# A change to a kernel

A Trainium2 kernel in Tile. Each change is traced through the code before it is run; then its result is given, and at the end why.

## The inputs

From the reference program:

~~~python
D_MODEL = 1024
BATCH = 1
SEQ = 256
DEPTH = 1
HEAD_DIM = 64
N_HEADS_MOBA = 8
N_HEADS_SB = 8
MOBA_WIDTH = N_HEADS_MOBA * HEAD_DIM
SB_WIDTH = N_HEADS_SB * HEAD_DIM
N_BRANCHES = 2
IN_WIDTH = 3 * MOBA_WIDTH + 3 * SB_WIDTH + N_BRANCHES * D_MODEL
MOBA_BLOCK = 256
MOBA_TOPK = 3
MOBA_Q_CHUNK = 16
SB_Q_BLOCK = 128
D_FF = 2816
CONV_WIDTH = 3
REL_BUCKETS = 32
REL_MAX_DIST = 128
NORM_EPS = 1e-6
NEG_INF = -1e30
kernel_name = 'hybrid_moba_stickbreaking_convffn_block'
_drawn_inputs = setup_inputs
def setup_inputs(seed: int = 0) -> dict:
    key = jax.random.key(seed)
    ks = jax.random.split(key, 16)
    f32 = jnp.float32
    nrm = lambda k, shp, sc: jax.random.normal(k, shp, f32) * sc
    return {
        'x': nrm(ks[0], (BATCH, SEQ, D_MODEL), 1.0),
        'c': nrm(ks[1], (BATCH, D_MODEL), 1.0),
        'w_ada': nrm(ks[2], (DEPTH, D_MODEL, 6 * D_MODEL), D_MODEL ** -0.5),
        'b_ada': nrm(ks[3], (DEPTH, 6 * D_MODEL), 0.02),
        'g_mix': 1.0 + nrm(ks[4], (DEPTH, D_MODEL), 0.05),
        'w_in': nrm(ks[5], (DEPTH, D_MODEL, IN_WIDTH), D_MODEL ** -0.5),
        'w_br_moba': nrm(ks[6], (DEPTH, MOBA_WIDTH, D_MODEL), MOBA_WIDTH ** -0.5),
        'w_br_sb': nrm(ks[7], (DEPTH, SB_WIDTH, D_MODEL), SB_WIDTH ** -0.5),
        'w_out': nrm(ks[8], (DEPTH, D_MODEL, D_MODEL), D_MODEL ** -0.5),
        'rel_bias': nrm(ks[9], (N_HEADS_MOBA, REL_BUCKETS), 0.5),
        'g_ffn': 1.0 + nrm(ks[10], (DEPTH, D_MODEL), 0.05),
        'w_up': nrm(ks[11], (DEPTH, D_MODEL, 2 * D_FF), D_MODEL ** -0.5),
        'w_conv': nrm(ks[12], (DEPTH, CONV_WIDTH, 2 * D_FF), CONV_WIDTH ** -0.5),
        'b_conv': nrm(ks[13], (DEPTH, 2 * D_FF), 0.02),
        'w_down': nrm(ks[14], (DEPTH, D_FF, D_MODEL), D_FF ** -0.5),
        'g_final': 1.0 + nrm(ks[15], (D_MODEL,), 0.05),
    }
def setup_inputs(seed=0):
    import zlib
    import numpy as np
    out = dict(_drawn_inputs(seed))
    spreads = {}
    factors = {'b_conv': 4.883}
    for name, (base, spread) in spreads.items():
        noise = np.random.default_rng([zlib.crc32(name.encode()), seed]).standard_normal(out[name].shape)
        drawn = base * np.exp(spread * noise) if base else spread * noise
        out[name] = __import__('jax').numpy.asarray(drawn.astype(out[name].dtype))
    for name, factor in factors.items():
        out[name] = (out[name] * factor).astype(out[name].dtype)
    return out
~~~

## The kernel

This version passes the check below. Parts that the changes do not touch are left out, as marked.

~~~python
import math
from contextlib import ExitStack
import concourse.bass as bass
import concourse.tile as tile
from concourse import mybir
from concourse.masks import make_identity
from concourse._compat import with_exitstack
F32 = mybir.dt.float32
F32R = mybir.dt.float32r
AF = mybir.ActivationFunctionType
ALU = mybir.AluOpType
AX = mybir.AxisListType
PSUM = bass.MemoryType.PSUM
DRAM = bass.MemoryType.DRAM
P = 128
D = 1024
KT = D // P
S = 256
NT = S // P
HD = 64
NH = 8
HW = NH * HD
NHP = NH // 2
DFF = 2816
NF = DFF // P
BUCKETS = 32
MAXD = 128
EPS = 1e-6
NEG = -1e30
def bucket_ranges():
    half = BUCKETS // 2
    def bucket(n):
        if n < half:
            return n
        v = half + int(math.log(n / half) / math.log(MAXD / half) * (BUCKETS - half) + 1e-9)
        return min(v, BUCKETS - 1)
# ... lines 37 to 43 left out
def block_kernel(ctx: ExitStack, tc: tile.TileContext, x, c, w_ada, b_ada, g_mix, w_in, w_br_moba,
# ... lines 45 to 48 left out
    w_ada, w_in, w_up, w_down, w_out = w_ada[0], w_in[0], w_up[0], w_down[0], w_out[0]
# ... lines 50 to 52 left out
    const = ctx.enter_context(tc.tile_pool(name="const", bufs=1))
    rawp = ctx.enter_context(tc.tile_pool(name="rawp", bufs=3))
    whp = ctx.enter_context(tc.tile_pool(name="whp", bufs=6))
    wlp = ctx.enter_context(tc.tile_pool(name="wlp", bufs=6))
    adap = ctx.enter_context(tc.tile_pool(name="adap", bufs=2))
    small = ctx.enter_context(tc.tile_pool(name="small", bufs=2))
    mm = ctx.enter_context(tc.tile_pool(name="mm", bufs=3, space=PSUM))
    pp = ctx.enter_context(tc.tile_pool(name="pp", bufs=1, space=PSUM))
    sm = ctx.enter_context(tc.tile_pool(name="sm", bufs=4, space=PSUM))
    dram = ctx.enter_context(tc.tile_pool(name="dram", bufs=1, space=DRAM))
    att_scope = ExitStack()
    att = att_scope.enter_context(tc.tile_pool(name="att", bufs=1))
    aw = att_scope.enter_context(tc.tile_pool(name="aw", bufs=1))
    def bank(pool, name):
        return pool.tile([P, 512], F32, tag="bank", name=name)
    def slot(tag, shape, dtype, name):
        return const.tile(shape, dtype, tag=tag, name=name)
    cr = const.tile([KT, P], F32, name="cr")
# ... lines 71 to 77 left out
    ones = const.tile([P, P], F32, name="ones")
    nc.vector.memset(ones, 1.0)
    neghalf = const.tile([P, 1], F32, name="neghalf")
    nc.vector.memset(neghalf, -0.5)
    ident = const.tile([P, P], F32, name="ident")
    nc.gpsimd.affine_select(ident, ones, pattern=[[1, P]], base=0, channel_multiplier=-1,
                            compare_op=ALU.is_equal, fill=0.0)
    ca = const.tile([P, KT], F32, name="ca")
    ce = const.tile([P, KT], F32, name="ce")
# ... lines 87 to 93 left out
    def warm_up(n):
        for _ in range(n):
            nc.tensor.matmul(warm[:, 0:P], ones, ident, start=True, stop=True)
    warm_up(24)
    def rstd_of(ss, name):
        ms = small.tile([P, 1], F32, tag="ms", name=f"ms_{name}")
        if ss.shape[1] == 2:
            nc.vector.tensor_add(ms, ss[:, 0:1], ss[:, 1:2])
            nc.vector.tensor_scalar(ms, ms, 1.0 / D, EPS, op0=ALU.mult, op1=ALU.add)
        else:
            nc.vector.tensor_scalar(ms, ss, 1.0 / D, EPS, op0=ALU.mult, op1=ALU.add)
        r = small.tile([P, 1], F32, tag="rstd", name=f"rstd_{name}")
        nc.gpsimd.tensor_tensor(r, ms, neghalf, op=ALU.pow)
        return r
    def raw_tile(name):
        return rawp.tile([P, 2048], F32, tag="raw", name=f"raw_{name}")
    def split(t, a, n, name, lo=None):
        wh = whp.tile([P, 1024], F32R, tag="wh", name=f"wh_{name}")
        wl = wlp.tile([P, 1024], F32R, tag="wl", name=f"wl_{name}")
        nc.scalar.copy(wh[:, :n], t[:, a:a + n])
        (lo or nc.vector).tensor_sub(wl[:, :n], t[:, a:a + n], wh[:, :n].bitcast(F32))
        return wh, wl
    def hilo(hi, lo, src_, scale=None):
        if scale is None:
            nc.scalar.copy(hi, src_)
            nc.vector.tensor_sub(lo, src_, hi.bitcast(F32))
        else:
            nc.scalar.activation(hi, src_, AF.Copy, scale=scale)
            nc.vector.scalar_tensor_tensor(lo, src_, scale, hi.bitcast(F32), op0=ALU.mult,
                                           op1=ALU.subtract)
    def tiles(*ts):
        def at(k):
            for t in ts:
                if k < t.shape[1]:
                    return t[:, k, :]
                k -= t.shape[1]
        return at
    def mm3(ps, xh, xl, k, t, wh, wl, c0, first, last):
        sl = slice(t * P, (t + 1) * P)
        n = ps.shape[-1]
        for i, (sx, w) in enumerate(((xh, wh), (xh, wl), (xl, wh))):
            nc.tensor.matmul(ps, sx(k)[:, sl], w[:, c0:c0 + n], start=first and i == 0, stop=last and i == 2)
    LOOK, PAIRS, RAWS = 2, 6, 3
    class Stage:
        def __init__(self, nm, kts, loader, xh, xl, finish, fm=False):
            self.nm, self.kts, self.loader = nm, kts, loader
            self.xh, self.xl, self.finish = xh, xl, finish
            self.fm = fm
            self.ps = [None] * NT
    class Stream:
        def __init__(self):
            self.units, self.raws = [], []
            self.banks, self.four = 0, False
            self.loaded = self.split_ = 0
            self.left, self.w = {}, {}
            self.events = 0
            self.on_pool = ()
        def add(self, st):
            first = len(self.units)
            for k0 in range(0, st.kts, 4):
                n = min(4, st.kts - k0)
                self.raws.append((st, k0, n, len(self.units)))
                for kk in range(0, n, 2):
                    self.left[len(self.units)] = NT
                    self.units.append((st, k0 + kk, len(self.raws) - 1, kk))
            return range(first, len(self.units))
# ... lines 160 to 175 left out
        def raw_done(self):
            return self.units[self.split_][2] if self.split_ < len(self.units) else len(self.raws)
        def bank(self, name):
            self.banks += self.four
            return bank(pp if self.four and self.banks % 4 == 0 else mm, name)
# ... lines 181 to 196 left out
        def mm_fm(self, u, w):
# ... lines 198 to 202 left out
            def product(n, f):
                kk, sx, wi = prods[n]
                nc.tensor.matmul(st.ps[f // 2][:, f % 2 * S:(f % 2 + 1) * S],
                                 wi[:, kk * 512 + f * P:kk * 512 + (f + 1) * P], sx(k0 + kk),
                                 start=first and n == 0 and f % 2 == 0, stop=last and n == 5 and f % 2 == 1)
            for half in range(2):
                if first:
                    st.ps[half] = self.bank(f"ps_{st.nm}_{half}")
                if first or last:
                    for n in range(6):
                        for f in (2 * half, 2 * half + 1):
                            product(n, f)
                else:
                    for n in range(3 * half, 3 * half + 3):
                        for f in range(4):
                            product(n, f)
                self.left[u] -= 1
                if last:
                    tasks.append([0, st.finish(None, (half, st.ps[half]))])
                self.events += 1
                tick()
    pin = tc.keep_in_program_order
    tasks = []
    def tick():
        for task in list(tasks):
            task[0] -= 1
            if task[0] < 0:
                try:
                    task[0] = (next(task[1]) or 1) - 1
                except StopIteration:
                    tasks.remove(task)
    def drain():
        while tasks:
            tick()
    def spawn(gen, delay=0):
        tasks.append([delay, gen])
    stream = Stream()
    def together(us):
        for u in us:
            for t in (None,) if stream.units[u][0].fm else range(NT):
                stream.mm(t, u)
    def staggered(us, lag):
        us = list(us)
        for i in range(len(us) + lag):
            if i >= lag:
                stream.mm(1, us[i - lag])
            if i < len(us):
                stream.mm(0, us[i])
    def columns(wv, c0):
        def loader(dst, k0, n):
            nc.sync.dma_start(dst, wv[k0 * P:(k0 + n) * P, c0:c0 + 512].rearrange("(k p) f -> p k f", p=P))
        return loader
    def norm1(t):
        sq = slot(f"xn{t}", [P, D], F32, f"sq{t}")
        ss = small.tile([P, 1], F32, tag="ss1", name=f"ss1_{t}")
        nc.scalar.activation(sq, xs[t], AF.Square, accum_out=ss)
        r = rstd_of(ss, f"n1_{t}")
        nc.vector.tensor_scalar(xs[t][:, :S], xs[t][:, :S], r, None, op0=ALU.mult)
        return r
    hh = slot("hh", [P, KT, S], F32R, "hh")
    hl = slot("hl", [P, KT, S], F32R, "hl")
    rrow = slot("row2", [NH, 512], F32, "rrow")
    rdram = dram.tile([NH, 512], F32, name="rdram")
    trif = slot("trif", [P, P], F32, "trif")
    def bias_rows():
        nc.gpsimd.memset(rrow, NEG)
        for b, (n0, n1) in bucket_ranges().items():
            n = n1 - n0 + 1
            nc.gpsimd.tensor_copy(rrow[:, 255 - n1:256 - n0], rb[:, b:b + 1].to_broadcast([NH, n]))
        nc.gpsimd.dma_start(rdram, rrow)
        nc.gpsimd.affine_select(trif, ones, pattern=[[-1, P]], base=0, channel_multiplier=1,
                                compare_op=ALU.is_ge, fill=0.0)
    def bias_load():
        nc.gpsimd.dma_start(toep, bass.AP(tensor=rdram.tensor, offset=rdram.offset,
                                          ap=[[1, P], [512, NH], [1, S]]))
        yield 1
    onesr = const.tile([P, P], F32R, name="onesr")
    tri = const.tile([P, P], F32R, name="tri")
    toep = att.tile([P, NH, S], F32, tag="gb", name="toep")
    QA, KA, VA, QB, KB, VB, GA, GB = 0, 512, 1024, 1536, 2048, 2560, 3072, 4096
    M = [8, 0, 0, 0, 0, 0, 0, 0]
    KV, KV0 = [4, 4, 5, 6, 7, 7, 7, 7], [5, 4]
    psqk = [bank(mm if i else pp, f"pA{i}") for i in range(4)]
    psv = [bank(sm, f"pV{t}") for t in range(NT)]
    def ada_slot(j):
        if j % 3 == 2:
            return att.tile([P, 2048], F32, tag="qk01", name=f"ada{j}")
        return slot(("h2h", "h2l")[j % 3], [P, 2048], F32, f"ada{j}")
    def ada_load(j):
        raw = ada_slot(j)
        for i in range(2):
            nc.sync.dma_start(raw[:, i * D:(i + 1) * D].rearrange("p (k f) -> p k f", f=P),
                              w_ada[:, i * D + j * P:i * D + (j + 1) * P].rearrange("(k p) f -> p k f", p=P))
        return raw.rearrange("p (i k f) -> p i k f", i=2, f=P)
    def win_load(j):
        raw = raw_tile(f"wA{j}")
        nc.sync.dma_start(raw[:, :1536], w_in[j * P:(j + 1) * P, QA:QA + 1536])
        return raw
    def kv(j, i):
        return KV0[i] if j == 0 else KV[j]
    def ada_mac(j, wk, acc=None, parts=slice(0, 2)):
        if acc is None:
            acc = small.tile([P, 2, P], F32, tag="acc0", name=f"acc0_{j}")
        a = acc[:, parts, :]
        for k in range(kv(j, parts.start)):
            if k == 0:
                nc.vector.tensor_scalar(a, wk[:, parts, 0, :], ca[:, 0:1], None, op0=ALU.mult)
            else:
                nc.vector.scalar_tensor_tensor(a, wk[:, parts, k, :], ca[:, k:k + 1], a, op0=ALU.mult, op1=ALU.add)
        return acc
    def transposes(j, ps, ts=range(NT)):
        for t in ts:
            nc.tensor.transpose(ps[:, t * P:(t + 1) * P], xs[t][:, j * P:(j + 1) * P], ident)
    def sums(j, ps, wk):
        for i in range(2):
            for k in range(kv(j, i), KT):
                nc.tensor.matmul(ps[:, S + i:S + i + 1], wk[:, i, k, :], ca[:, k:k + 1],
                                 start=i == 0 and k == kv(j, 0), stop=False)
    def acc_sums(j, ps, acc, parts=(0, 1)):
        for i in parts:
            nc.tensor.matmul(ps[:, S + i:S + i + 1], acc[:, i, :], ones[:, 0:1], start=False, stop=i == 1)
    def products(j, wp):
        def qk(n, f):
            nc.tensor.matmul(psqk[f // 2][:, f % 2 * S:(f % 2 + 1) * S], wp[0][n == 2][:, f * P:(f + 1) * P],
                             (hh, hl, hh)[n][:, j, :], start=j == 0 and n == 0 and f % 2 == 0,
                             stop=j == KT - 1 and n == 2 and f % 2 == 1)
        def v(n, t):
            nc.tensor.matmul(psv[t], (hh, hl, hh)[n][:, j, t * P:(t + 1) * P], wp[1][n == 2][:, 0:512],
                             start=j == 0 and n == 0, stop=j == KT - 1 and n == 2)
        if j == KT - 1:
            for b in (0, 2, 1, 3):
                for n in range(3):
                    for f in (2 * b, 2 * b + 1):
                        qk(n, f)
                        yield
            for t in range(NT):
                for n in range(3):
                    v(n, t)
                    yield
            return
        for n in range(3):
            for f in range(KT):
                qk(n, f)
                yield
            for t in range(NT):
                v(n, t)
                yield
    def run(gen, n=None):
        while n is None or n > 0:
            if next(gen, gen) is gen:
                return
            n = None if n is None else n - 1
    def modulated(j, ps):
        ab = small.tile([P, 2], F32, tag="ab", name=f"ab_{j}")
        nc.vector.tensor_scalar(ab[:, 0:1], ps[:, S + 1:S + 2], b1[:, 8 + j:9 + j], gmix[:, j:j + 1],
                                op0=ALU.add, op1=ALU.mult)
        nc.vector.tensor_scalar(ab[:, 1:2], ps[:, S:S + 1], vc[:, j:j + 1], None, op0=ALU.add)
        hf = small.tile([P, 512], F32, tag="hf", name=f"hf_{j}", bufs=3)[:, :S]
        nc.scalar.activation(hf, ps[:, :S], AF.Identity, bias=ab[:, 1:2], scale=ab[:, 0:1])
        nc.scalar.copy(hh[:, j, :], hf)
        return hf
    wks = {0: ada_load(0)}
    vr = const.tile([108, P], F32, name="vr")
    for a, e, v in ((0, 48, b_ada), (48, 56, g_mix), (56, 64, g_ffn), (64, 108, b_conv)):
        nc.sync.dma_start(vr[a:e], v.rearrange("o (r p) -> (o r) p", p=P))
    rb = const.tile([NH, BUCKETS], F32, name="rb")
# ... lines 369 to 379 left out
    vc = const.tile([P, 108], F32, name="vc")
    nc.scalar.copy(vc, vps[:, :108])
    b1 = const.tile([P, 48], F32, name="b1")
# ... lines 383 to 386 left out
    def w_hi(j):
        wh = whp.tile([P, 1024], F32R, tag="wh", name=f"whA{j}"), whp.tile([P, 1024], F32R, tag="wh", name=f"whB{j}")
        for i, a, n in ((0, 0, 512), (0, 512, 512), (1, 0, 512)) if j == 0 else ((0, 0, 1024), (1, 0, 512)):
            nc.scalar.copy(wh[i][:, a:a + n], wws[j][:, i * 1024 + a:i * 1024 + a + n])
            yield wh
    def w_lo(j, wh):
        wl = wlp.tile([P, 1024], F32R, tag="wl", name=f"wlA{j}"), wlp.tile([P, 1024], F32R, tag="wl", name=f"wlB{j}")
        def piece(eng, i, a, n):
            eng.tensor_sub(wl[i][:, a:a + n], wws[j][:, i * 1024 + a:i * 1024 + a + n], wh[i][:, a:a + n].bitcast(F32))
        piece(nc.gpsimd, 1, 0, 512)
        return [(wh[i], wl[i]) for i in range(2)], [lambda: piece(nc.vector, 0, 0, 1024)]
    def h_lo(j, hf):
        (nc.gpsimd if j > 1 else nc.vector).tensor_sub(hl[:, j, :], hf, hh[:, j, :].bitcast(F32))
    def load_on(j):
        if j + 3 < KT:
            wks[j + 3] = ada_load(j + 3)
        if j + 2 < KT:
            wws[j + 2] = win_load(j + 2)
    ps = bank(sm, "h1_0")
# ... lines 406 to 414 left out
    for j in range(KT):
# ... lines 416 to 418 left out
        wp, fill = w_lo(j, wh)
# ... lines 420 to 435 left out
        if j == 3:
            nc.scalar.copy(onesr, ones)
            nc.scalar.copy(tri, trif)
        tick()
    start.close()
    drain()
    def tokens(tp, n, back):
        tp = tp[:, 0:n * P].rearrange("p (a b) -> p a b", a=n)
        return tp[:, :, ::-1] if back else tp
    class QK:
        def __init__(self):
            self.q, self.k = {}, {}
        def place(self, tile_, at, what, pairs, ps, back=False):
            for i, hp in enumerate(pairs):
                getattr(self, what)[hp] = tile_[:, at + i, :], tile_[:, KT // 2 + at + i, :]
            n = len(pairs)
            hilo(*(tile_[:, m:m + n, :].rearrange("p a (b c) -> p (a b) c", c=P) for m in (at, KT // 2 + at)),
                 tokens(ps, 2 * n, back), 0.125 if what == "q" else None)
            yield 1
    def v_operand(nm):
        vh = att.tile([P, NT, HW], F32R, tag="vh", name=f"{nm}h")
        vl = att.tile([P, NT, HW], F32R, tag="vl", name=f"{nm}l")
        def put(t, ps):
            hilo(vh[:, t, :], vl[:, t, :], ps)
            yield 1
        return vh, vl, put
    def pv(ph, pl, vh, vl, hp, oh, ol, nm):
        po = bank(pp, f"po_{nm}")
        o = po.rearrange("p (h s) -> p h s", h=2)
        cols = slice(hp * P, (hp + 1) * P)
        seq = ((vh, ph), (vh, pl), (vl, ph))
        for i, (v, p_) in enumerate(seq):
            nc.tensor.matmul(o, v[:, 0, cols], p_[:, :, 0:S], start=i == 0, stop=False)
# ... lines 469 to 471 left out
        for h in range(2):
            rows = slice(h * HD, (h + 1) * HD)
            hilo(oh[rows, hp, :], ol[rows, hp, :], po[rows, h * S:(h + 1) * S])
    def pair_scores(kind, hp, qk, blocks, nm):
        (qh, ql), (kh, kl) = qk.q[hp], qk.k[hp]
        ps = [bank(sm, f"{nm}_{2 * hp + e}") for e in range(2)]
        for q, k, cs in blocks:
            for i, (q_, k_) in enumerate(((qh, kh), (qh, kl), (ql, kh))):
                for e in range(2):
                    rows = slice(e * HD, (e + 1) * HD)
                    a, b = (q_[rows, q], k_[rows, k]) if kind == "q" else (k_[rows, k], q_[rows, q])
                    nc.tensor.matmul(ps[e][:, cs], a, b, start=i == 0, stop=i == 2)
        return ps
    W = S + P
    parts = (slice(0, S), slice(S, W))
    def pair_tile(tag, nm, dtype=F32):
        return aw.tile([P, 2, W], dtype, tag=tag, name=nm, bufs=2 if tag in ("zs", "ph") else 1)
    def moba_pair(hp, qk, v, oh, ol):
        ps = pair_scores("q", hp, qk, ((slice(P, S), slice(0, S), parts[0]), (slice(0, P), slice(0, P), parts[1])), "s")
        yield 2
        sb = pair_tile("zs", f"sb_{hp}")
        mx = small.tile([P, 4], F32, tag="mx", name=f"mx_{hp}")
        su = small.tile([P, 4], F32, tag="su", name=f"su_{hp}")
        each = [(e, i, cs, slice(2 * e + i, 2 * e + i + 1)) for e in range(2) for i, cs in enumerate(parts)]
        for e, i, cs, m in each:
            nc.vector.tensor_tensor_reduce(sb[:, e, cs], ps[e][:, cs], toep[:, 2 * hp + e, i * P:S], 1.0, NEG, ALU.add,
                                           ALU.max, mx[:, m])
        nc.vector.tensor_scalar(mx, mx, -1.0, None, op0=ALU.mult)
        yield 2
        for e, i, cs, m in each:
            nc.scalar.activation(sb[:, e, cs], sb[:, e, cs], AF.Exp, bias=mx[:, m], accum_out=su[:, m])
        yield 3
        nc.vector.reciprocal(su, su)
        for e, i, cs, m in each:
            nc.gpsimd.tensor_scalar(sb[:, e, cs], sb[:, e, cs], su[:, m], 1.0, op0=ALU.mult, op1=ALU.mult)
        yield 2
        ph, pl = pair_tile("ph", f"ph_{hp}", F32R), pair_tile("pl", f"pl_{hp}", F32R)
        tps = []
        for e in range(2):
            tp = bank(sm, f"pt_{hp}{e}")
            for i, c0 in enumerate((S, 0, P)):
                nc.tensor.transpose(tp[:, i * P:(i + 1) * P], sb[:, e, c0:c0 + P], ident)
            back = tokens(tp, 3, True)
            hi, lo = (x_[:, e, :].rearrange("p (a b) -> p a b", a=3) for x_ in (ph, pl))
            nc.scalar.copy(hi, back)
            tps.append((hi, lo, back))
        yield 2
        for hi, lo, back in tps:
            nc.vector.tensor_sub(lo, back, hi.bitcast(F32))
        yield 2
        heads_done.extend((hp, hp))
        yield from pv(ph, pl, v[0], v[1], hp, oh, ol, f"m{hp}")
    def past(t):
        d = t.rearrange("p e (a b) -> p e a b", b=P)
        for e in range(2):
            x_ = d[:, e, 0:3:2, :]
            nc.gpsimd.affine_select(x_, x_, pattern=[[0, 2], [1, P]], base=0, channel_multiplier=-1,
                                    compare_op=ALU.is_gt, fill=0.0)
    def stick_pair(hp, qk, v, oh, ol):
        z = pair_scores("k", hp, qk, ((slice(0, S), slice(0, P), parts[0]), (slice(P, S), slice(P, S), parts[1])), "z")
        yield 1
        zs = pair_tile("zs", f"zs_{hp}")
        for e in range(2):
            nc.scalar.copy(zs[:, e, :], z[e][:, 0:W])
        t = pair_tile("t", f"t_{hp}")
        nc.scalar.activation(t, zs, AF.Abs)
        nc.scalar.activation(t, t, AF.Exp, scale=-1.0)
        nc.scalar.activation(t, t, AF.Ln, bias=1.0)
        yield 4
        nc.vector.scalar_tensor_tensor(t, zs, 0.0, t, op0=ALU.max, op1=ALU.add)
        past(t)
        kh_, kl_ = pair_tile("kh", f"lkh_{hp}", F32R), pair_tile("kl", f"lkl_{hp}", F32R)
        nc.gpsimd.tensor_scalar(kh_, t, 1.0, 1.0, op0=ALU.mult, op1=ALU.mult)
        yield 3
        nc.vector.tensor_sub(kl_, t, kh_.bitcast(F32))
        yield 3
        cu = [bank(sm, f"cu_{2 * hp + e}")[:, 0:W] for e in range(2)]
        for e in range(2):
            for i, r in enumerate((kl_, kh_)):
                nc.tensor.matmul(cu[e], tri, r[:, e, :], start=i == 0, stop=False)
                nc.tensor.matmul(cu[e][:, P:S], onesr, r[:, e, S:W], start=False, stop=i == 1)
        yield 2
        for e in range(2):
            nc.vector.tensor_sub(zs[:, e, :], zs[:, e, :], cu[e])
        nc.scalar.activation(zs, zs, AF.Exp)
        past(zs)
        ph, pl = pair_tile("ph", f"ah_{hp}", F32R), pair_tile("pl", f"al_{hp}", F32R)
        nc.gpsimd.tensor_scalar(ph, zs, 1.0, 1.0, op0=ALU.mult, op1=ALU.mult)
        yield 4
        nc.vector.tensor_sub(pl, zs, ph.bitcast(F32))
        yield 2
        heads_done.extend((hp, hp))
        yield from pv(ph, pl, v[0], v[1], hp, oh, ol, f"s{hp}")
    def heads(kind, qk, v, oh, ol, starts):
        for hp in range(NHP):
            while stream.events < starts[hp]:
                yield 1
            spawn(kind(hp, qk, v, oh, ol))
    def acc_tile(nm):
        return slot("row2", [P, D], F32, f"acc_{nm}") if nm != "gtf" else ffn.tile([P, D], F32, name="acc_gtf")
    def ada_part(base, nm, starts):
        acc = acc_tile(nm)
        w = []
        def mac(k):
            if k == 0:
                nc.vector.tensor_scalar(acc, w[k], ca[:, 0:1], None, op0=ALU.mult)
            else:
                nc.vector.scalar_tensor_tensor(acc, w[k], ca[:, k:k + 1], acc, op0=ALU.mult, op1=ALU.add)
        for k in range(KT):
            while stream.events < starts[k]:
                yield 1
            w.append(adap.tile([P, D], F32, tag="ada", name=f"ada_{nm}{k}"))
            pin(nc.sync.dma_start(w[k], w_ada[k * P:(k + 1) * P, base:base + D]))
            if k:
                mac(k - 1)
# ... lines 587 to 589 left out
    def bcast_part(base, nm, g, starts, halves):
        nc.gpsimd.dma_start(g[0:1, :], b_ada[:, base:base + D])
        acc = yield from ada_part(base, nm, starts)
        nc.vector.tensor_add(acc[0:1, :], acc[0:1, :], g[0:1, :])
        if halves:
            parts = [adap.tile([P, D], F32R, tag="ada", name=f"bc_{nm}{i}") for i in range(2)]
            hilo(parts[0], parts[1], acc)
        yield 1
        for i in range(2):
            ps = bank(sm, f"bc_{nm}{i}")
            if not halves:
                nc.tensor.matmul(ps, ones, acc[:, i * 512:(i + 1) * 512], start=True, stop=True)
            for n, part in enumerate(parts if halves else ()):
                nc.tensor.matmul(ps, onesr, part[:, i * 512:(i + 1) * 512], start=n == 0, stop=n == 1)
            nc.scalar.copy(g[:, i * 512:(i + 1) * 512], ps)
            yield 1
    gt_m = slot("row1", [P, D], F32, "gt_m")
    ab2 = const.tile([P, 2, KT], F32, name="ab2")
    def modulation(starts):
        yield from bcast_part(2 * D, "gtm", gt_m, starts[0:KT], False)
        for i, nm in enumerate(("shf", "scf")):
            acc = yield from ada_part((3 + i) * D, nm, starts[(i + 1) * KT:])
            yield 3
            ps = bank(sm, f"ps_{nm}")
            for j in range(KT):
                nc.tensor.matmul(ps[:, j:j + 1], acc[:, j * P:(j + 1) * P], ones[:, 0:1], start=True, stop=True)
            if i == 0:
                nc.vector.tensor_add(ab2[:, 1, :], ps[:, :KT], vc[:, 24:32])
            else:
                nc.vector.tensor_add(ab2[:, 0, :], ps[:, :KT], b1[:, 32:40])
                nc.vector.tensor_mul(ab2[:, 0, :], ab2[:, 0, :], gffn)
            yield 1
    gates, done = {}, []
    def gate_put(i):
        def put(t, ps):
            g = i // 2
            if g not in gates:
                gates[g] = att.tile([P, NT, D], F32, tag=("ga", "gb")[g], name=f"gate{g}")
            nc.scalar.copy(gates[g][:, t, i % 2 * 512:(i % 2 + 1) * 512], ps)
            done.append((i, t))
            yield 1
        return put
    def sigmoids():
        while len(heads_done) < 2 * NHP:
            yield 1
        for g in range(2):
            for t in range(NT):
                while (2 * g + 1, t) not in done:
                    yield 1
                pin(nc.scalar.activation(gates[g][:, t, :], gates[g][:, t, :], AF.Sigmoid))
    heads_done = []
    qka, qkb = QK(), QK()
    va, vb = v_operand("va"), None
    ta = [slot(s_, [P, KT, S], F32R, f"{x_}a") for x_, s_ in (("q", "h2h"), ("k", "h2l"))]
    for i in range(2):
        spawn(qka.place(ta[0], 2 * i, "q", (2 * i, 2 * i + 1), psqk[i], True))
        spawn(qka.place(ta[1], 2 * i, "k", (2 * i, 2 * i + 1), psqk[2 + i]))
    for t in range(NT):
        spawn(va[2](t, psv[t]), 2)
    oah, oal = (slot(f"x{i}", [P, NHP, S], F32R, f"oa{i}") for i in range(2))
    obh, obl = (slot(f"xn{i}", [P, NHP, S], F32R, f"ob{i}") for i in range(2))
    def pairs_loader(p0):
        def loader(dst, k0, n):
            for i, c0 in enumerate((QB, KB)):
                nc.sync.dma_start(dst[:, :, i * 256:(i + 1) * 256],
                                  w_in[k0 * P:(k0 + n) * P, c0 + p0 * P:c0 + p0 * P + 256]
                                  .rearrange("(k p) f -> p k f", p=P))
        return loader
    tb = {}
    def pairs_put(p0):
        def put(t, ps):
            if p0 not in tb:
                tb[p0] = (att.tile([P, KT, S], F32R, tag="qk01", name="qk01") if p0 == 0
                          else slot("h2h", [P, KT, S], F32R, "qk23"))
            i, ps = ps
            yield from qkb.place(tb[p0], 2 * i, "qk"[i], (p0, p0 + 1), ps)
        return put
    vbs = []
    def vb_put(t, ps):
        if not vbs:
            vbs.extend(v_operand("vb"))
        yield from vbs[2](t, ps)
    def gate_stage(i):
        return Stage(f"gate{i}", KT, columns(w_in, GA + i * 512), tiles(hh), tiles(hl), gate_put(i))
    front = [Stage("qkb0", KT, pairs_loader(0), tiles(hh), tiles(hl), pairs_put(0), fm=True), gate_stage(0),
             Stage("qkb2", KT, pairs_loader(2), tiles(hh), tiles(hl), pairs_put(2), fm=True),
             Stage("vb", KT, columns(w_in, VB), tiles(hh), tiles(hl), vb_put)] + [gate_stage(i) for i in (1, 2, 3)]
    units = [stream.add(st) for st in front]
    zh = slot("hh", [P, KT, S], F32R, "zh")
    zl = slot("hl", [P, KT, S], F32R, "zl")
    def ya_put(i):
        def put(t, ps):
            g = gates[0][:, t, i * 512:(i + 1) * 512]
            nc.vector.tensor_mul(g, g, ps)
            yield 3
        return put
    def yb_put(i):
        def put(t, ps):
            g0, g1 = (gates[g][:, t, i * 512:(i + 1) * 512] for g in range(2))
            nc.vector.tensor_mul(g1, g1, ps)
            nc.vector.tensor_add(g0, g0, g1)
            if i == 1 and t == 1:
                for tt in range(NT):
                    xr[tt] = slot(f"x{tt}", [P, D], F32, f"xr{tt}")
                    nc.sync.dma_start(xr[tt], x[tt * P:(tt + 1) * P, :])
            yield 3
            tp = bank(sm, f"zt{t}{i}")
            for a in range(4):
                nc.tensor.transpose(tp[:, a * P:(a + 1) * P], g0[:, a * P:(a + 1) * P], ident)
            s4 = slice(4 * i, 4 * i + 4)
            tsl = slice(t * P, (t + 1) * P)
            hilo(zh[:, s4, tsl], zl[:, s4, tsl], tp.rearrange("p (a b) -> p a b", a=4))
        return put
    xr, xn = [None] * NT, [None] * NT
    ss2 = [small.tile([P, 2], F32, tag="ss2", name=f"ss2_{t}") for t in range(NT)]
    h2 = []
    def residual(t, ps, sl, row, ss, e):
        nc.vector.tensor_mul(e, ps, row[:, sl])
        nc.vector.tensor_add(xr[t][:, sl], xr[t][:, sl], e)
        nc.scalar.activation(e, xr[t][:, sl], AF.Square, accum_out=ss)
    def out_put(i):
        def put(t, ps):
            with tc.high_priority(offset=0):
                if i == 0:
                    xn[t] = slot(f"xn{t}", [P, D], F32, f"xn{t}")
                sl = slice(i * 512, (i + 1) * 512)
                residual(t, ps, sl, gt_m, ss2[t][:, i:i + 1], xn[t][:, sl])
            if i == 0:
                return
            if not h2:
                h2.extend(slot(n, [P, KT, S], F32R, f"{n}_") for n in ("h2h", "h2l"))
            with tc.high_priority(offset=200):
                r = rstd_of(ss2[t], f"n2_{t}")
                for half in range(2):
                    sl = slice(half * 512, (half + 1) * 512)
                    nc.vector.tensor_scalar(xn[t][:, sl], xr[t][:, sl], r, None, op0=ALU.mult)
            yield 2
            tsl = slice(t * P, (t + 1) * P)
            tp = []
            for half in range(2):
                tp.append(bank(sm, f"h2t{t}{half}"))
                for a in range(4):
                    j = half * 4 + a
                    with tc.high_priority(offset=400):
                        nc.tensor.transpose(tp[half][:, a * P:(a + 1) * P], xn[t][:, j * P:(j + 1) * P], ident)
            for half in range(2):
                with tc.high_priority(offset=0):
                    hf = small.tile([P, 4, P], F32, tag="hf", name=f"h2f{t}{half}", bufs=3)
                    for a in range(4):
                        j = half * 4 + a
                        s_ = tp[half][:, a * P:(a + 1) * P]
                        if a % 2:
                            nc.vector.tensor_scalar(hf[:, a, :], s_, ab2[:, 0, j:j + 1], ab2[:, 1, j:j + 1],
                                                    op0=ALU.mult, op1=ALU.add)
                        else:
                            nc.scalar.activation(hf[:, a, :], s_, AF.Identity, bias=ab2[:, 1, j:j + 1],
                                                 scale=ab2[:, 0, j:j + 1])
                    s4 = slice(half * 4, half * 4 + 4)
                    hilo(h2[0][:, s4, tsl], h2[1][:, s4, tsl], hf)
        return put
    def h2_at(i):
        return lambda k: h2[i][:, k, :]
    y_units = [stream.add(Stage(f"ya{i}", NHP, columns(w_br_moba, i * 512), tiles(oah), tiles(oal), ya_put(i)))
               for i in range(2)]
    y_units += [stream.add(Stage(f"yb{i}", NHP, columns(w_br_sb, i * 512), tiles(obh), tiles(obl), yb_put(i)))
                for i in range(2)]
    out_units = [stream.add(Stage(f"out{i}", KT, columns(w_out, i * 512), tiles(zh), tiles(zl), out_put(i)))
                 for i in range(2)]
    def up_loader(g):
        def loader(dst, k0, n):
            for part in range(2):
                c0 = part * DFF + g * 256
                nc.sync.dma_start(dst[:, :, part * 256:(part + 1) * 256],
                                  w_up[k0 * P:(k0 + n) * P, c0:c0 + 256].rearrange("(k p) f -> p k f", p=P))
        return loader
    def up_put(g):
        ue, cv = [None] * NT, [None] * 2
        def put(t, ps):
            if t is not None:
                ue[t] = ffn.tile([P, 512], F32, tag="ue", name=f"ue{g}_{t}", bufs=2)
                nc.scalar.copy(ue[t], ps)
                if t == 0:
                    return
                yield 1
            for part in range(2) if t is not None else ps[:1]:
                cv[part] = ct = ffn.tile([P, 2, S], F32, tag="cv", name=f"cv{g}{part}", bufs=4)
                if t is None:
                    tp = ps[1]
                else:
                    tp = bank(sm, f"ut{g}{part}")
                    for b in range(2):
                        for tt in range(NT):
                            nc.tensor.transpose(tp[:, b * S + tt * P:b * S + (tt + 1) * P],
                                                ue[tt][:, part * 256 + b * P:part * 256 + (b + 1) * P], ident)
                for b in range(2):
                    fb = part * NF + 2 * g + b
                    nc.scalar.activation(ct[:, b, :], tp[:, b * S:(b + 1) * S], AF.Identity,
                                         bias=bconv[:, fb:fb + 1], scale=wc[:, 88 + fb:89 + fb])
                yield 1 if t is None else 6
                for b in range(2):
                    fb = part * NF + 2 * g + b
                    for d in (1, 2):
                        nc.vector.scalar_tensor_tensor(ct[:, b, d:], tp[:, b * S:(b + 1) * S - d],
                                                       wc[:, (2 - d) * 44 + fb:(2 - d) * 44 + fb + 1], ct[:, b, d:],
                                                       op0=ALU.mult, op1=ALU.add)
                if part == 0:
                    if t is None:
                        return
                    yield 1
            nc.scalar.activation(cv[1], cv[1], AF.Gelu_apprx_tanh)
            yield 1
            nc.vector.tensor_mul(cv[0], cv[0], cv[1])
            i, k = (0, 2 * g) if 2 * g < KT else (1, 2 * g - KT)
            nc.scalar.copy(ah[i][:, k:k + 2, :], cv[0])
            yield 1
            nc.vector.tensor_sub(al[i][:, k:k + 2, :], cv[0], ah[i][:, k:k + 2, :].bitcast(F32))
        return put
    def stacked(ts):
        def at(k):
            return ts[0][:, k, :] if k < KT else ts[1][:, k - KT, :]
        return at
    ah, al, ss3 = [], [], []
    up_units = [stream.add(Stage(f"up{g}", KT, up_loader(g), h2_at(0), h2_at(1), up_put(g), fm=g > 0))
                for g in range(NF // 2)]
    def down_put(i):
        def put(t, ps):
            n = len(down_parts[i])
            for a, w in down_parts[i]:
                col = pre[t][1]
                e = small.tile([P, 512], F32, tag="hf", name=f"fy{t}{a}", bufs=3)[:, :w]
                residual(t, ps[:, a - i * 512:a - i * 512 + w], slice(a, a + w), gt_f, ss3[t][:, col:col + 1], e)
                first = col == 0
                pre[t][1] += 1
                if first:
                    pre[t][2] = small.tile([P, 3], F32, tag="msx", name=f"ms3_{t}")
                ms = pre[t][2][:, col:col + 1]
                nc.vector.tensor_scalar(ms, ss3[t][:, col:col + 1], 1.0 / D, EPS if first else pre[t][0],
                                        op0=ALU.mult, op1=ALU.add)
                pre[t][0] = ms
            if i == 0:
                yo[t] = slot(f"xn{t}", [P, D], F32, f"yo{t}")
                nc.vector.tensor_mul(yo[t][:, 0:512], xr[t][:, 0:512], gfin[:, 0:512])
                return
            rs = small.tile([P, 1], F32, tag="rstd", name=f"rstd_n3_{t}")
            nc.gpsimd.tensor_tensor(rs, pre[t][0], neghalf, op=ALU.pow)
            nc.scalar.mul(yo[t][:, 0:512], yo[t][:, 0:512], rs)
            nc.sync.dma_start(out[t * P:(t + 1) * P, 0:512], yo[t][:, 0:512])
            nc.vector.scalar_tensor_tensor(yo[t][:, 512:], xr[t][:, 512:], rs, gfin[:, 512:], op0=ALU.mult,
                                           op1=ALU.mult)
            nc.scalar.dma_start(out[t * P:(t + 1) * P, 512:], yo[t][:, 512:])
            yield 1
        return put
    pre = [[None, 0, None] for _ in range(NT)]
    down_parts = [[(0, 512)], [(512, 256), (768, 256)]]
    yo = [None] * NT
    down_units = [stream.add(Stage(f"down{i}", NF, columns(w_down, i * 512), stacked(ah), stacked(al), down_put(i)))
                  for i in range(2)]
    stream.on_pool = up_units[0][0:2]
    spawn(modulation([3 + int(2.5 * i) for i in range(3 * KT)]))
    spawn(heads(moba_pair, qka, va, oah, oal, [5 + 5 * hp for hp in range(NHP)]))
    spawn(heads(stick_pair, qkb, vbs, obh, obl, [25 + 5 * hp for hp in range(NHP)]))
    spawn(sigmoids())
    for us in units:
        together(us)
    together([u for us in y_units[:2] for u in us])
    staggered([u for us in y_units[2:] for u in us], 6)
    stream.four = True
    staggered([u for us in out_units for u in us], 4)
    att_scope.close()
    ffn = ctx.enter_context(tc.tile_pool(name="ffn", bufs=1))
    wcr = [slot("trif", [88, P], F32, "wcr0"), slot("wcr1", [44, P], F32, "wcr1")]
    wcf = w_conv.rearrange("k (r p) -> (k r) p", p=P)
    nc.gpsimd.dma_start(wcr[0], wcf[0:88])
    nc.gpsimd.dma_start(wcr[1], wcf[88:132])
    for l_, n in ((ah, "hh"), (al, "hl")):
        l_.append(slot(n, [P, KT, S], F32R, f"{n}_a0"))
        l_.append(ffn.tile([P, NF - KT, S], F32R, name=f"{n}_a1"))
    staggered(up_units[0], 4)
# ... lines 868 to 870 left out
    wc = const.tile([P, 132], F32, name="wc")
    nc.vector.tensor_copy(wc, wps[:, 0:132])
    gt_f = slot("row2", [P, D], F32, "gt_f")
    e0 = stream.events
    spawn(bcast_part(5 * D, "gtf", gt_f, [e0 + 6 * i for i in range(KT)], True))
    for us in up_units[1:]:
        together(us)
    gfin = slot("row1", [P, D], F32, "gfin")
    nc.gpsimd.dma_start(gfin, bass.AP(tensor=g_final.tensor, offset=g_final.offset, ap=[[0, P], [1, D]]))
    ss3.extend(small.tile([P, 3], F32, tag="ss3", name=f"ss3_{t}") for t in range(NT))
    together(down_units[0])
    staggered(down_units[1], 4)
    drain()
_INS = ['x', 'c', 'w_ada', 'b_ada', 'g_mix', 'w_in', 'w_br_moba', 'w_br_sb', 'w_out', 'rel_bias', 'g_ffn',
        'w_up', 'w_conv', 'b_conv', 'w_down', 'g_final']
_OUTS = [((1, 256, 1024), 'float32')]
def kernel(**inputs):
# ... lines 888 to 894 left out
    for name in _INS:
        a = _np.ascontiguousarray(inputs[name])
        arrays[f"in_{name}_dram"] = a
        args.append(nc.dram_tensor(f"in_{name}_dram", a.shape, _mybir.dt.from_np(a.dtype), kind="ExternalInput").ap())
    for i, (shape, dtype) in enumerate(_OUTS):
        dt = _mybir.dt.from_np(_np.dtype(dtype))
        args.append(nc.dram_tensor(f"out_{i}_dram", shape, dt, kind="ExternalOutput").ap())
    with _tile.TileContext(nc) as tc:
        block_kernel(tc, *args)
    r = _run(nc, [arrays], core_ids=[0])
    got = tuple(r.results[0][f"out_{i}_dram"] for i in range(len(_OUTS)))
    return got[0]
~~~

## The check

Each version is built for the chip and then run in the instruction-level simulator with its race detector on. The run must end, and the outputs must be finite and agree with the reference within bounds. A version can fail by a data race, a semaphore race, a deadlock, NaN or inf, wrong values, a read of memory that it has not written, or a refusal by the build. The simulator fills memory that was never written with NaN and refuses most reads of bytes that still belong to an earlier tile. Tile gives a tile its slot at its first write; tiles of one tag take their slots in the order in which the code first writes them, while other ready work may be reordered; a deadlock over slots is found when the kernel is built. The race detector takes semaphore waits and drains, with what follows from them, as order. Queue order serves between TensorE's matmuls and transposes, except in the row-tile case below; on another engine it does not order a compute instruction's write after an earlier compute instruction's read, whatever the distance. It also counts as data races, when nothing orders them, two engines on one PSUM bank and 32-partition quadrant, reads included; two matmuls from different row tiles of one tiling mode into one bank and quadrant; and two Pool instructions in which different Q7 cores both read or both write the same 16 partitions, the cores being counted from each operand's start partition. A wait on an engine's compute instruction covers its earlier compute instructions. Most reads of SBUF or PSUM bytes last written under another tensor's name are refused, padding included.

## Change 1, to the kernel above

~~~diff
--- before.py
+++ after.py
@@ -286,7 +286,7 @@
     psv = [bank(sm, f"pV{t}") for t in range(NT)]
     def ada_slot(j):
         if j % 3 == 2:
-            return att.tile([P, 2048], F32, tag="qk01", name=f"ada{j}")
+            return att.tile([P, 2048], F32, tag="gc", name=f"ada{j}")
         return slot(("h2h", "h2l")[j % 3], [P, 2048], F32, f"ada{j}")
     def ada_load(j):
         raw = ada_slot(j)
@@ -503,7 +503,7 @@
         yield 3
         nc.vector.reciprocal(su, su)
         for e, i, cs, m in each:
-            nc.gpsimd.tensor_scalar(sb[:, e, cs], sb[:, e, cs], su[:, m], 1.0, op0=ALU.mult, op1=ALU.mult)
+            nc.scalar.activation(sb[:, e, cs], sb[:, e, cs], AF.Copy, scale=su[:, m])
         yield 2
         ph, pl = pair_tile("ph", f"ph_{hp}", F32R), pair_tile("pl", f"pl_{hp}", F32R)
         tps = []
@@ -526,23 +526,26 @@
         for e in range(2):
             x_ = d[:, e, 0:3:2, :]
             nc.gpsimd.affine_select(x_, x_, pattern=[[0, 2], [1, P]], base=0, channel_multiplier=-1,
-                                    compare_op=ALU.is_gt, fill=0.0)
+                                    compare_op=ALU.is_gt, fill=NEG)
     def stick_pair(hp, qk, v, oh, ol):
         z = pair_scores("k", hp, qk, ((slice(0, S), slice(0, P), parts[0]), (slice(P, S), slice(P, S), parts[1])), "z")
         yield 1
         zs = pair_tile("zs", f"zs_{hp}")
         for e in range(2):
             nc.scalar.copy(zs[:, e, :], z[e][:, 0:W])
+        past(zs)
+        yield 2
         t = pair_tile("t", f"t_{hp}")
+        if hp == 0:
+            pin(nc.scalar.preload_act_table_set("natural_log_exp_and_others"))
         nc.scalar.activation(t, zs, AF.Abs)
         nc.scalar.activation(t, t, AF.Exp, scale=-1.0)
         nc.scalar.activation(t, t, AF.Ln, bias=1.0)
-        yield 4
+        yield 3
         nc.vector.scalar_tensor_tensor(t, zs, 0.0, t, op0=ALU.max, op1=ALU.add)
-        past(t)
         kh_, kl_ = pair_tile("kh", f"lkh_{hp}", F32R), pair_tile("kl", f"lkl_{hp}", F32R)
-        nc.gpsimd.tensor_scalar(kh_, t, 1.0, 1.0, op0=ALU.mult, op1=ALU.mult)
-        yield 3
+        nc.scalar.copy(kh_, t)
+        yield 2
         nc.vector.tensor_sub(kl_, t, kh_.bitcast(F32))
         yield 3
         cu = [bank(sm, f"cu_{2 * hp + e}")[:, 0:W] for e in range(2)]
@@ -554,10 +557,9 @@
         for e in range(2):
             nc.vector.tensor_sub(zs[:, e, :], zs[:, e, :], cu[e])
         nc.scalar.activation(zs, zs, AF.Exp)
-        past(zs)
         ph, pl = pair_tile("ph", f"ah_{hp}", F32R), pair_tile("pl", f"al_{hp}", F32R)
-        nc.gpsimd.tensor_scalar(ph, zs, 1.0, 1.0, op0=ALU.mult, op1=ALU.mult)
-        yield 4
+        nc.scalar.copy(ph, zs)
+        yield 3
         nc.vector.tensor_sub(pl, zs, ph.bitcast(F32))
         yield 2
         heads_done.extend((hp, hp))
@@ -619,24 +621,22 @@
                 nc.vector.tensor_add(ab2[:, 0, :], ps[:, :KT], b1[:, 32:40])
                 nc.vector.tensor_mul(ab2[:, 0, :], ab2[:, 0, :], gffn)
             yield 1
-    gates, done = {}, []
+    gates = {}
     def gate_put(i):
         def put(t, ps):
             g = i // 2
             if g not in gates:
-                gates[g] = att.tile([P, NT, D], F32, tag=("ga", "gb")[g], name=f"gate{g}")
-            nc.scalar.copy(gates[g][:, t, i % 2 * 512:(i % 2 + 1) * 512], ps)
-            done.append((i, t))
+                gates[g] = att.tile([P, NT, D], F32, tag=("ga", "gc")[g], name=f"gate{g}")
+            gt = gates[g][:, t, i % 2 * 512:(i % 2 + 1) * 512]
+            if i < 2:
+                nc.scalar.activation(gt, ps, AF.Tanh, scale=0.5)
+            else:
+                nc.scalar.copy(gt, ps)
+                while len(heads_done) < 2 * NHP:
+                    yield 1
+                pin(nc.scalar.activation(gt, gt, AF.Tanh, scale=0.5))
             yield 1
         return put
-    def sigmoids():
-        while len(heads_done) < 2 * NHP:
-            yield 1
-        for g in range(2):
-            for t in range(NT):
-                while (2 * g + 1, t) not in done:
-                    yield 1
-                pin(nc.scalar.activation(gates[g][:, t, :], gates[g][:, t, :], AF.Sigmoid))
     heads_done = []
     qka, qkb = QK(), QK()
     va, vb = v_operand("va"), None
@@ -659,7 +659,7 @@
     def pairs_put(p0):
         def put(t, ps):
             if p0 not in tb:
-                tb[p0] = (att.tile([P, KT, S], F32R, tag="qk01", name="qk01") if p0 == 0
+                tb[p0] = (att.tile([P, KT, S], F32R, tag="gb", name="qk01") if p0 == 0
                           else slot("h2h", [P, KT, S], F32R, "qk23"))
             i, ps = ps
             yield from qkb.place(tb[p0], 2 * i, "qk"[i], (p0, p0 + 1), ps)
@@ -671,22 +671,23 @@
         yield from vbs[2](t, ps)
     def gate_stage(i):
         return Stage(f"gate{i}", KT, columns(w_in, GA + i * 512), tiles(hh), tiles(hl), gate_put(i))
-    front = [Stage("qkb0", KT, pairs_loader(0), tiles(hh), tiles(hl), pairs_put(0), fm=True), gate_stage(0),
-             Stage("qkb2", KT, pairs_loader(2), tiles(hh), tiles(hl), pairs_put(2), fm=True),
-             Stage("vb", KT, columns(w_in, VB), tiles(hh), tiles(hl), vb_put)] + [gate_stage(i) for i in (1, 2, 3)]
+    front = [gate_stage(0), gate_stage(1)] + [
+        Stage("qkb0", KT, pairs_loader(0), tiles(hh), tiles(hl), pairs_put(0), fm=True),
+        Stage("qkb2", KT, pairs_loader(2), tiles(hh), tiles(hl), pairs_put(2), fm=True),
+        Stage("vb", KT, columns(w_in, VB), tiles(hh), tiles(hl), vb_put), gate_stage(2), gate_stage(3)]
     units = [stream.add(st) for st in front]
     zh = slot("hh", [P, KT, S], F32R, "zh")
     zl = slot("hl", [P, KT, S], F32R, "zl")
     def ya_put(i):
         def put(t, ps):
             g = gates[0][:, t, i * 512:(i + 1) * 512]
-            nc.vector.tensor_mul(g, g, ps)
+            nc.vector.scalar_tensor_tensor(g, g, 1.0, ps, op0=ALU.add, op1=ALU.mult)
             yield 3
         return put
     def yb_put(i):
         def put(t, ps):
             g0, g1 = (gates[g][:, t, i * 512:(i + 1) * 512] for g in range(2))
-            nc.vector.tensor_mul(g1, g1, ps)
+            nc.vector.scalar_tensor_tensor(g1, g1, 1.0, ps, op0=ALU.add, op1=ALU.mult)
             nc.vector.tensor_add(g0, g0, g1)
             if i == 1 and t == 1:
                 for tt in range(NT):
@@ -698,7 +699,7 @@
                 nc.tensor.transpose(tp[:, a * P:(a + 1) * P], g0[:, a * P:(a + 1) * P], ident)
             s4 = slice(4 * i, 4 * i + 4)
             tsl = slice(t * P, (t + 1) * P)
-            hilo(zh[:, s4, tsl], zl[:, s4, tsl], tp.rearrange("p (a b) -> p a b", a=4))
+            hilo(zh[:, s4, tsl], zl[:, s4, tsl], tp.rearrange("p (a b) -> p a b", a=4), 0.5)
         return put
     xr, xn = [None] * NT, [None] * NT
     ss2 = [small.tile([P, 2], F32, tag="ss2", name=f"ss2_{t}") for t in range(NT)]
@@ -846,9 +847,8 @@
                   for i in range(2)]
     stream.on_pool = up_units[0][0:2]
     spawn(modulation([3 + int(2.5 * i) for i in range(3 * KT)]))
-    spawn(heads(moba_pair, qka, va, oah, oal, [5 + 5 * hp for hp in range(NHP)]))
-    spawn(heads(stick_pair, qkb, vbs, obh, obl, [25 + 5 * hp for hp in range(NHP)]))
-    spawn(sigmoids())
+    spawn(heads(moba_pair, qka, va, oah, oal, [2 + 5 * hp for hp in range(NHP)]))
+    spawn(heads(stick_pair, qkb, vbs, obh, obl, [26, 31, 36, 41]))
     for us in units:
         together(us)
     together([u for us in y_units[:2] for u in us])
~~~

### Trace

1. Hunks in order.
 - `ada_slot`: tiles j = 2 and 5 move from att tag "qk01" to a new tag "gc".
 - `moba_pair`: the scaling of `sb` moves from Pool to ScalarE, in place, with `scale=su[:, m]`.
 - `past`: the fill becomes `NEG`. `stick_pair` masks `zs` once, before Abs, with new yields. A table preload is pinned for hp 0. `kh_` and `ph` are written by `nc.scalar.copy`.
 - Gates: Sigmoid becomes `AF.Tanh` with `scale=0.5`. gate1 moves from "gb" to "gc". `done` and `sigmoids` are removed.
 - `pairs_put`: qk01 moves to tag "gb", behind `toep`.
 - `front`: gate0 and gate1 go first, then qkb0, qkb2, vb, gate2, gate3.
 - `ya_put`, `yb_put`: `(g + 1) * ps`; the `hilo` into `zh`/`zl` gains scale 0.5.
 - Starts: moba becomes 2, 7, 12, 17; stick becomes 26, 31, 36, 41.

2. Space. "qk01" held [P,2048] F32, 8 KiB a partition. "gc" holds ada2, ada5 and gate1 [P,2,1024], also 8 KiB. "gb" holds toep [P,8,256] and qk01 [P,8,256], 8 KiB. One tag leaves and one arrives, so the total does not move.

3. Event clock. A stage with KT = 8 has 4 units and two events a unit, so 8 events: gate0 1-8, gate1 9-16, qkb0 17-24, qkb2 25-32, vb 33-40, gate2 41-48, gate3 49-56. The ya stages have 2 units each: 57-64. yb starts at 65. The body of the token-major `mm` is left out; one event and one tick a call is read from `mm_fm`, whose printed tail shows `self.events += 1` and `tick()`.

4. Does qk01 take toep's slot while toep still has readers? `heads` spawns moba pair 3 at event 17. The loop runs over `list(tasks)`, so its body begins at tick 18. After `yield 2`, the `tensor_tensor_reduce` calls that read `toep` are emitted at tick 20. qkb0 appends its finish at event 23 (half 0) and 24 (half 1), and `place` runs in that tick. All toep readers precede qk01's first write, which therefore waits for VectorE. Those readers need sm banks, `qka` and a "zs" slot, and nothing from qk01, so no cycle forms.

5. Does "gc" hold? ada2, ada5 and gate1 are first written in that order. The ada readers belong to the opening loop, ended by `drain()`. gate1's first write is the ScalarE copy near event 47. Each half row of both token tiles is written by the `copy` in gate2 or gate3 before `yb_put` reads it.

6. Are names present when stick pairs start early? Pair 0 runs at tick 27; `qkb.q[0]` and `qkb.k[0]` are set at 23 and 24. Pair 2 runs at tick 37; its entries are set at 31 and 32. The `v[0]` of `vbs` is first indexed in `pv`, at 27+1+2+3+2+3+2+3+2 = 45, and vb finishes around 40. For moba pair 0 at tick 3, the `qka.place` tasks run at tick 1. `va` is emitted at tick 3 and first used by `pv` at 16.

7. Is `obh` emitted before yb reads it? Pair 3 is spawned at 41, runs at 42 and reaches `pv` at 60. The old figures were 40, 41 and 41+19 = 60. yb's first product is at event 65, so the head outputs are in place.

8. Slots in aw. The stick pairs' `zs` live from offset 1 to 16 with starts 5 apart and two buffers, so zs_2 (tick 38) waits for zs_0 (last read at tick 43). Its score banks z_2 hold two of four sm banks meanwhile; cu_0 at tick 38 takes the other two. Pair 0 then ends without z_2. z_3 at 42 can take cu_0's banks, and cu_1 at 43 takes z_2's, once zs_0 frees zs_2's copies. zs_1 then ends and frees z_3. `t` spans 30-35 with the next at 35; `kh` spans 33-38 with the next at 38; pair 0 stands earlier in the task list in both. `kl` is 35-38 then 40, `pl` 43-45 then 48. Modulation banks are filled and read without any of these tiles. This closes without a cycle.

9. Mask values. `past(zs)` covers column blocks 0 and 2, the diagonal blocks of [0:256] and [256:384], and keeps i − p > 0, as before. A masked entry gives |zs| = 1e30, exp(−1e30) = 0, ln(1) = 0, and max(−1e30, 0) + 0 = 0, the zero that the old mask of `t` wrote. Later zs − cu stays near −1e30 and its Exp is 0, so the second mask is not needed. Nothing forms inf − inf or 0 × inf. The Trainium skill's ScalarE page gives exp of −Inf as 0, which suits large negative inputs.

10. Gate algebra. sigmoid(x) = 0.5(1 + tanh(x/2)). `scalar_tensor_tensor(g, g, 1.0, ps, op0=ALU.add, op1=ALU.mult)` gives (1 + tanh)·y in both branches. The sum is transposed, and the single 0.5 is applied in `hilo`: hi = Copy(0.5·src) and lo = 0.5·src − hi. Every consumer of the gates goes through that `hilo`, so the factor appears once.

11. Operand rules. The ya and yb ops have one PSUM input, and so does the scaled `hilo`; the Trainium skill's PSUM page allows VectorE one tensor input from PSUM. The `hi` and source shapes are both [P,4,128]. The moved work on ScalarE is SBUF to SBUF, with F32R outputs as `hilo` already has. A [P,1] scale with Copy is within what the ScalarE page describes (scale as a per-partition pointer). `nc.scalar.mul(..., rs)` shows the same scaling elsewhere.

12. Did removing `sigmoids` drop an order? The tanh of gates 0 and 1 reads PSUM directly in the same put, before ya at 57. For gates 2 and 3 the wait is `len(heads_done) < 2 * NHP`, that is 8, met at tick 31 by four moba pairs at two entries each. So it does not block, and the in-place tanh is emitted near 47-56, ahead of yb. It shares ScalarE with Exp/Ln work; the table pass places loads, so a mixed order costs time, not values.

13. Pins. The preload at tick 30 has no tile operand. Even if a pin orders all ScalarE work around it, work before tick 30 (sb, ph and zs_0 copies) needs only earlier releases. The tanh near 47 waits for the gate2 product; zs_3's copies at 43 need pl_1 at 48, which runs on VectorE from ph_1, copied at 45. No ScalarE instruction before a pin needs one after it. What `preload_act_table_set` accepts cannot be seen; the set name is a shipped one holding exp and ln.

14. gate0 takes the fourth "bank" tile of mm, behind psqk[1], psqk[2] and psqk[3], whose only readers are the `place` tasks emitted at tick 1. The gate puts release the banks through ScalarE reads, as the earlier copies did. `units` follows the order of `front`, so raws are loaded in the order in which they are consumed. `ahead` is left out.

15. Weighing. No certain fault appears. The riskiest new access is qk01 in toep's slot, closed by the moba starts ending in 17 (last toep read at tick 20) against the qkb0 finish at 23. The remaining doubts are the preload call and unseen lines. The forecast is a pass.

Verdict before the run: it passes the check (chance of passing: 80 in 100).

### Result

The version passed the check. It also gave the right result on a Trainium2 chip.

## Why change 1 passed

A near version read memory that it had not written, or went out of bounds:

~~~text
RuntimeError: Attempt to read data for sbuf tensor ob0_772 (id: 113) accessed memory that's potentially conflicting with
  - sq0_172 (line 69, id: 28)
~~~

From that version to this one:

~~~diff
--- before.py
+++ after.py
@@ -629,5 +629,5 @@
                 gates[g] = att.tile([P, NT, D], F32, tag=("ga", "gc")[g], name=f"gate{g}")
             gt = gates[g][:, t, i % 2 * 512:(i % 2 + 1) * 512]
-            if i < 3:
+            if i < 2:
                 nc.scalar.activation(gt, ps, AF.Tanh, scale=0.5)
             else:
@@ -672,8 +672,8 @@
     def gate_stage(i):
         return Stage(f"gate{i}", KT, columns(w_in, GA + i * 512), tiles(hh), tiles(hl), gate_put(i))
-    front = [gate_stage(i) for i in range(3)] + [
+    front = [gate_stage(0), gate_stage(1)] + [
         Stage("qkb0", KT, pairs_loader(0), tiles(hh), tiles(hl), pairs_put(0), fm=True),
         Stage("qkb2", KT, pairs_loader(2), tiles(hh), tiles(hl), pairs_put(2), fm=True),
-        Stage("vb", KT, columns(w_in, VB), tiles(hh), tiles(hl), vb_put), gate_stage(3)]
+        Stage("vb", KT, columns(w_in, VB), tiles(hh), tiles(hl), vb_put), gate_stage(2), gate_stage(3)]
     units = [stream.add(st) for st in front]
     zh = slot("hh", [P, KT, S], F32R, "zh")
@@ -848,6 +848,6 @@
     stream.on_pool = up_units[0][0:2]
     spawn(modulation([3 + int(2.5 * i) for i in range(3 * KT)]))
-    spawn(heads(moba_pair, qka, va, oah, oal, [4 + 5 * hp for hp in range(NHP)]))
-    spawn(heads(stick_pair, qkb, vbs, obh, obl, [34, 38, 43, 47]))
+    spawn(heads(moba_pair, qka, va, oah, oal, [2 + 5 * hp for hp in range(NHP)]))
+    spawn(heads(stick_pair, qkb, vbs, obh, obl, [26, 31, 36, 41]))
     for us in units:
         together(us)
~~~

The weakest place is the write of the last stick pair into `obh` and `obl` before the yb products read it. Both tiles take slots that `sq0` and `sq1` held. Rule, from the check: most reads of bytes last written under another name are refused.

Here the last start is 41, so the body runs at tick 42. The yields 1+2+3+2+3+2+3+2 = 18 bring `pv` to tick 60. The writing `hilo` follows after whatever `pv` yields in its left-out lines. yb0 starts at event 65. Its second unit, with k tiles 2 and 3, is the first to read `obh[:, 3, :]`, and its products are emitted before tick 66.

In the near version `[34, 38, 43, 47]` runs pair 3 at 48 and reaches `pv` at 66. The yb0 products over that row for token tile 0 (event 66) were therefore already emitted, with no write to wait for. The message fits: a read of `ob0` that meets `sq0`, the earlier tile of tag "xn0". It names the tensors, not the instruction; apart from the `hilo` that has just written its rows, only the yb products read `obh`, so the reader is a yb matmul. `[26, 31, 36, 41]` keeps this right, and the older starts, ending at 40 with 19 ticks, also gave 60.

The trace in hindsight. The forecast was right. Step 7 decided it: start 41, body 42, `pv` at 60, first yb product at 65, and all four recount correctly. Step 11 errs in one detail without effect: the scaled `sb` is an F32 tile, and of the work moved to ScalarE only `kh_` and `ph` have F32R outputs. Step 15 ranked the `toep` slot as riskiest (20 against 23, also correct), though the near run broke at the place step 7 had closed. Step 7 rests partly on left-out lines: `pv` is a generator, and its yield before `hilo` is not printed, so 60 is a lower bound for the write. Steps 3 and 14 rest on the left-out `mm` and loading code, step 13 on a preload call whose definition is not printed. The pass settles the preload and the slot order for this version, and shows that the yield is short enough; the chip run agrees on the values.

To carry over. When a change moves the starts of tasks that are emitted by event count, add the yields of the last task up to its write and compare with the event of the first stage that reads the tile. A read emitted first finds the slot's earlier tile.
